# A change to a kernel

A Trainium2 kernel in Tile. Each change is traced through the code before it is run; then its result is given, and at the end why.

## The inputs

From the reference program:

~~~python
D_MODEL = 1024
BATCH = 1
SEQ = 1024
DEPTH = 1
POOL_WINDOWS = (2, 4, 8, 16)
POOL_GROUPS = len(POOL_WINDOWS)
POOL_WIDTH = D_MODEL // 2
POOL_GROUP_DIM = POOL_WIDTH // POOL_GROUPS
HEAD_DIM = 64
N_Q_HEADS = D_MODEL // 128
N_KV_HEADS = 2
Q_PER_KV = N_Q_HEADS // N_KV_HEADS
ATTN_WIDTH = N_Q_HEADS * HEAD_DIM
KV_WIDTH = N_KV_HEADS * HEAD_DIM
WINDOW = 128
BLOCK = WINDOW
ROPE_THETA = 10000.0
N_BRANCHES = 2
IN_COLS = POOL_WIDTH + ATTN_WIDTH + 2 * KV_WIDTH + N_BRANCHES * D_MODEL
SPLITS = (POOL_WIDTH, POOL_WIDTH + ATTN_WIDTH, POOL_WIDTH + ATTN_WIDTH + KV_WIDTH,
          POOL_WIDTH + ATTN_WIDTH + 2 * KV_WIDTH)
N_GROUPS = 4
EXPERTS_PER_GROUP = 8
N_EXPERTS = N_GROUPS * EXPERTS_PER_GROUP
TOP_K = 2
D_EXPERT = D_MODEL // 2
MOE_BLOCK = 128
ALPHA = (2 * DEPTH) ** 0.25
BETA = (8 * DEPTH) ** -0.25
LN_EPS = 1e-5
kernel_name = "hybrid_pool_bandattn_hiermoe_encoder"
_drawn_inputs = setup_inputs
def setup_inputs(seed: int = 0) -> dict:
    key = jax.random.key(seed)
    ks = jax.random.split(key, 24)
    n = jax.random.normal
    f32 = jnp.float32
    C = POOL_GROUP_DIM
    return {
        "x": n(ks[0], (BATCH, SEQ, D_MODEL), f32),
        "w_in": n(ks[1], (DEPTH, D_MODEL, IN_COLS), f32) * D_MODEL ** -0.5,
        "b_in": 0.02 * n(ks[2], (DEPTH, IN_COLS), f32),
        "w_pool_mix": n(ks[3], (DEPTH, POOL_GROUPS, C, C), f32) * C ** -0.5,
        "b_pool_mix": 0.02 * n(ks[4], (DEPTH, POOL_GROUPS, C), f32),
        "pool_scale": 1.0 + 0.1 * n(ks[5], (DEPTH, POOL_WIDTH), f32),
        "attn_sink": 0.5 * n(ks[6], (DEPTH, N_Q_HEADS), f32),
        "w_pool_br": n(ks[7], (DEPTH, POOL_WIDTH, D_MODEL), f32) * POOL_WIDTH ** -0.5,
        "w_attn_br": n(ks[8], (DEPTH, ATTN_WIDTH, D_MODEL), f32) * ATTN_WIDTH ** -0.5,
        "w_o": n(ks[9], (DEPTH, D_MODEL, D_MODEL), f32) * D_MODEL ** -0.5 * BETA,
        "ln1_g": 1.0 + 0.02 * n(ks[10], (DEPTH, D_MODEL), f32),
        "ln1_b": 0.02 * n(ks[11], (DEPTH, D_MODEL), f32),
        "w_router_group": n(ks[12], (DEPTH, D_MODEL, N_GROUPS), f32) * D_MODEL ** -0.5,
        "b_router_group": 0.01 * n(ks[13], (DEPTH, N_GROUPS), f32),
        "w_router_expert": n(ks[14], (DEPTH, D_MODEL, N_EXPERTS), f32) * D_MODEL ** -0.5,
        "b_router_expert": 0.01 * n(ks[15], (DEPTH, N_EXPERTS), f32),
        "w_gate": n(ks[16], (DEPTH, N_EXPERTS, D_MODEL, D_EXPERT), f32) * D_MODEL ** -0.5,
        "w_up": n(ks[17], (DEPTH, N_EXPERTS, D_MODEL, D_EXPERT), f32) * D_MODEL ** -0.5,
        "w_down": n(ks[18], (DEPTH, N_EXPERTS, D_EXPERT, D_MODEL), f32) * D_EXPERT ** -0.5 * BETA,
        "ln2_g": 1.0 + 0.02 * n(ks[19], (DEPTH, D_MODEL), f32),
        "ln2_b": 0.02 * n(ks[20], (DEPTH, D_MODEL), f32),
    }
def setup_inputs(seed=0):
    import zlib
    import numpy as np
    out = dict(_drawn_inputs(seed))
    spreads = {}
    factors = {'b_in': 5.678,
     'b_pool_mix': 5.576,
     'attn_sink': 29.696,
     'b_router_group': 28.661,
     'b_router_expert': 23.646,
     'ln2_g': 8.05,
     'ln2_b': 8.368}
    for name, (base, spread) in spreads.items():
        noise = np.random.default_rng([zlib.crc32(name.encode()), seed]).standard_normal(out[name].shape)
        drawn = base * np.exp(spread * noise) if base else spread * noise
        out[name] = __import__('jax').numpy.asarray(drawn.astype(out[name].dtype))
    for name, factor in factors.items():
        out[name] = (out[name] * factor).astype(out[name].dtype)
    return out
~~~

## The kernel

This version passes the check below. Parts that the changes do not touch are left out, as marked.

~~~python
import math
from contextlib import ExitStack
import numpy as np
import concourse.bass as bass
import concourse.tile as tile
from concourse import mybir
from concourse.bass import ds
from concourse._compat import with_exitstack
F32 = mybir.dt.float32
F32R = mybir.dt.float32r
BF = mybir.dt.bfloat16
I32 = mybir.dt.int32
AF = mybir.ActivationFunctionType
ALU = mybir.AluOpType
AX = mybir.AxisListType
PSUM = bass.MemoryType.PSUM
DRAM = bass.MemoryType.DRAM
S = 1024
D = 1024
NT = S // 128
KT = D // 128
HD = 64
NH = 8
NKV = 2
NG = 4
EPG = 8
NE = 32
DE = 512
ALPHA = 2.0 ** 0.25
EPS = 1e-5
OVF_MAX = 32
FIXED = 4
NV = NE - FIXED
CAPS = [128] * 7 + [96] * 9 + [64] * 12
RANKS = S + 128
NBIG = 20
def f(ap):
    return ap.bitcast(F32)
# ... lines 39 to 45 left out
):
# ... lines 47 to 56 left out
    const = ctx.enter_context(tc.tile_pool(name="const", bufs=1))
    big = ctx.enter_context(tc.tile_pool(name="big", bufs=NBIG))
    dram = ctx.enter_context(tc.tile_pool(name="dram", bufs=1, space=DRAM))
    ctx.enter_context(tc.manual_schedule())
    def bigtile(shape, dt, name):
        return big.tile(shape, dt, name=name, tag="b")
    def bcast(ap, n, parts=128):
        return bass.AP(tensor=ap.tensor, offset=ap.offset, ap=[[0, parts], [1, n]])
    x1d = dram.tile([S + 128, D], F32, name="x1d")
    accd = dram.tile([S + 128, D], F32, name="accd")
    tabd = dram.tile([RANKS * NE, 2], I32, name="tabd")
    ident = const.tile([128, 128], F32, name="ident")
    identb = const.tile([128, 128], BF, name="identb")
    maskb = const.tile([128, 2, 128], BF, name="maskb")
    sinkb = const.tile([128, NH], F32, name="sinkb")
    nsinkb = const.tile([128, NH], F32, name="nsinkb")
    def split(hi, lo, src):
        act.activation(hi, src, AF.Copy)
        dve.tensor_sub(lo, src, f(hi))
    def split_new(name, raw):
        hi, lo = [bigtile(list(raw.shape), F32R, name + a) for a in "hl"]
        split(hi, lo, raw)
        return hi, lo
    def mm3(ps, lhs, rhs, first, last):
        (lh, ll), (rh, rl) = lhs, rhs
        pe.matmul(ps, lh, rh, start=first, stop=False)
        pe.matmul(ps, lh, rl, start=False, stop=False)
        pe.matmul(ps, ll, rh, start=False, stop=last)
    HALF = [slice(0, 512), slice(512, 1024)]
    xh = [bigtile([128, 2, S], F32R, f"xh{j}") for j in range(4)]
    xl = [bigtile([128, 2, S], F32R, f"xl{j}") for j in range(4)]
    def xpair(k, sl):
        return xh[k // 2][:, k % 2, sl], xl[k // 2][:, k % 2, sl]
    pa = ExitStack()
    attc = pa.enter_context(tc.tile_pool(name="attc", bufs=1, reuse_waits="tile"))
    attp = pa.enter_context(tc.tile_pool(name="attw", bufs=1, reuse_waits="tile"))
    pap = pa.enter_context(tc.tile_pool(name="pap", bufs=1, space=PSUM, reuse_waits="tile"))
    xs = [bigtile([128, 2, D], F32, f"x{j}") for j in range(4)]
    def load_x(i):
        sp.dma_start(xs[i // 2][:, i % 2, :], x[i * 128:(i + 1) * 128])
# ... lines 97 to 103 left out
    bq = attc.tile([128, 768], F32, name="bq")
    sp.dma_start(bq, bcast(b_in[512:1280], 768))
    rope = attc.tile([128, NT, 2, HD], F32, name="rope")
# ... lines 107 to 109 left out
    maskf = attp.tile([128, 2, 128], F32, name="maskf", tag="pl", bufs=3)
    sp.dma_start(maskf, c_mask)
    sp.dma_start(sinkb, bcast(attn_sink, NH))
    bch = const.tile([128, 20], F32, name="bch")
# ... lines 114 to 120 left out
    def transpose_x(i):
        for kk in range(2):
            tag, bufs = (("s", 2), (f"pT{i % 2}", 1))[kk]
            ps = pap.tile([128, 4, 128], F32, name="xT", tag=tag, bufs=bufs)
            for c in range(4):
                k = 4 * kk + c
                pe.transpose(ps[:, c, :], xs[i // 2][:, i % 2, k * 128:(k + 1) * 128], ident)
            for c in range(2):
                j = 2 * kk + c
                split(xh[j][:, :, i * 128:(i + 1) * 128], xl[j][:, :, i * 128:(i + 1) * 128],
                      ps[:, 2 * c:2 * c + 2, :])
    def rope_apply(t, i, n, tmp):
        tv = t.rearrange("p (h a d) -> p h a d", h=n, a=2)
        sv = tmp.rearrange("p (h a d) -> p h a d", h=n, a=2)
        th = t.rearrange("p (h d) -> p h d", h=n)
        for a in range(2):
            pool.tensor_mul(sv[:, :, a, :], tv[:, :, 1 - a, :],
                            rope[:, i, 1, a * 32:(a + 1) * 32][:, None, :].to_broadcast([128, n, 32]))
        pool.tensor_mul(th, th, rope[:, i, 0, :][:, None, :].to_broadcast([128, n, HD]))
        pool.tensor_add(t, t, tmp)
    KV, KD = {}, {}
    def kv_proj(i):
        ps = pap.tile([128, 256], F32, name="kvp", tag="mt"[i % 2])
        for k in range(KT):
            mm3(ps, xpair(k, slice(i * 128, (i + 1) * 128)), (wkvh[:, k, :], wkvl[:, k, :]),
                k == 0, k == KT - 1)
        kv = attp.tile([128, 256], F32, name="kv", bufs=2)
        dve.tensor_add(kv, ps, bq[:, 512:768])
        tmp = attp.tile([128, 128], F32, name="ktmp", tag="tmpa")
        rope_apply(kv[:, 0:128], i, NKV, tmp)
        KV[i] = kv
    def kv_split(i):
        kv = KV[i]
        for h in range(NKV):
            split(vS[0][:, i, h, h * 64:(h + 1) * 64], vS[1][:, i, h, h * 64:(h + 1) * 64],
                  kv[:, 128 + h * 64:128 + (h + 1) * 64])
        kd = attp.tile([128, 2, NKV, 2, HD], F32R, name="kd", tag="ph", bufs=3)
        krv = kv[:, 0:128].rearrange("p (h d) -> p h d", h=NKV)
        for r in range(2):
            act.activation(kd[:, 0, :, r, :], krv, AF.Copy)
        for r in range(2):
            dve.tensor_sub(kd[:, 1, :, r, :], krv, f(kd[:, 0, :, r, :]))
        KD[i] = kd
    def k_transpose(i):
        ps = pap.tile([128, 2, NKV, 128], F32, name="kTp", tag="o")
        for a in range(2):
            for h in range(NKV):
                pe.transpose(ps[:, a, h, :], f(KD[i][:, a, h].rearrange("p r d -> p (r d)")), ident)
        for a in range(2):
            act.activation(kT[a][:, :, i * 128:(i + 1) * 128], ps[:, a], AF.Copy)
# ... lines 171 to 179 left out
    QS, QH, QP = {}, {}, {}
    def q_proj(i, k):
        if k == 0:
            QP[i] = pap.tile([128, 512], F32, name="qp", tag="m")
        mm3(QP[i], xpair(k, slice(i * 128, (i + 1) * 128)),
            (wqh[k // 4][:, k % 4, :], wql[k // 4][:, k % 4, :]), k == 0, k == KT - 1)
        if k == KT - 1:
            q = attp.tile([128, 512], F32, name="q")
            dve.tensor_add(q, QP[i], bq[:, 0:512])
            tmp = attp.tile([128, 512], F32, name="qtmp", tag="tmpa")
            rope_apply(q, i, NH, tmp)
            QP[i] = q
    def q_split(i):
        qh = attp.tile([128, NH, 2, HD], F32R, name="qh")
        split(qh[:, :, 0, :], qh[:, :, 1, :], QP[i].rearrange("p (h d) -> p h d", h=NH))
        QH[i] = qh
    def q_transpose(i, hh):
        if hh == 0:
            QS[i] = attp.tile([128, NH, 128], F32R, name="qs", bufs=2)
        ps = pap.tile([128, 4, 128], F32, name="qTp", tag="t")
        for c in range(4):
            h = 4 * hh + c
            pe.transpose(ps[:, c, :], f(QH[i][:, h].rearrange("p r d -> p (r d)")), ident)
        act.activation(QS[i][:, 4 * hh:4 * hh + 4, :], ps, AF.Copy)
    SC, PR, ST, PT, OP, RS = {}, {}, {}, {}, {}, {}
    def krange(b):
        return max(b - 1, 0), min(b + 1, NT - 1)
    def score(n):
        b, h = divmod(n, NH)
# ... lines 209 to 211 left out
        ps = pap.tile([128, 384], F32, name="sc", tag="s", bufs=2)
# ... lines 213 to 219 left out
        if h == 0:
            ST[b] = attp.tile([128, 4, NH], F32, name="st", bufs=3)
        st = ST[b]
        dve.tensor_reduce(st[:, 0, h:h + 1], ps[:, :nk * 128], axis=AX.X, op=ALU.max)
        dve.scalar_tensor_tensor(st[:, 1, h:h + 1], st[:, 0, h:h + 1], -(HD ** -0.5), nsinkb[:, h:h + 1],
                                 op0=ALU.mult, op1=ALU.min)
        SC[n] = ps
    def exps(n):
        b, h = divmod(n, NH)
        k0, k1 = krange(b)
        nk = k1 - k0 + 1
        ps, st = SC[n], ST[b]
        p = attp.tile([128, 384], F32, name="p", bufs=2)
        act.activation(p[:, :nk * 128], ps[:, :nk * 128], AF.Exp, bias=st[:, 1, h:h + 1],
                       scale=HD ** -0.5, accum_out=st[:, 2, h:h + 1])
        PR[n] = p
    def p_transpose(n):
        b, h = divmod(n, NH)
        g = h % 4
        k0, k1 = krange(b)
        for kt in range(k1 - k0 + 1):
            if g == 0:
                PT[kt] = pap.tile([128, 4, 128], F32, name="pT", tag=f"pT{kt}")
            pe.transpose(PT[kt][:, g, :], PR[n][:, kt * 128:(kt + 1) * 128], ident)
    PS = {}
    def pv_evac(b, kv):
        k0, k1 = krange(b)
        for kt in range(k1 - k0 + 1):
            ph = attp.tile([128, 4, 128], F32R, name="ph", bufs=3)
            pl = attp.tile([128, 4, 128], F32R, name="pl", bufs=3)
            split(ph, pl, PT[kt])
            PS[b, kv, kt] = ph, pl
    def pv(b, kv, kt):
        k0, k1 = krange(b)
        if kt > k1 - k0:
            return
        if kv == 0 and kt == 0:
            OP[b] = pap.tile([128, 512], F32, name="op", tag="o")
        ph, pl = PS[b, kv, kt]
        mm3(OP[b], (vS[0][:, k0 + kt, kv, :], vS[1][:, k0 + kt, kv, :]),
            (ph.rearrange("p g q -> p (g q)"), pl.rearrange("p g q -> p (g q)")),
            kv == 0 and kt == 0, kv == 1 and kt == k1 - k0)
    def norm_a(b):
        st = ST[b]
        dve.tensor_add(st[:, 3, :], sinkb, st[:, 1, :])
        act.activation(st[:, 3, :], st[:, 3, :], AF.Exp)
    def norm_b(b):
        st = ST[b]
        dve.tensor_add(st[:, 3, :], st[:, 3, :], st[:, 2, :])
        dve.reciprocal(st[:, 3, :], st[:, 3, :])
        rx = attp.tile([128, 4, 2, HD], F32, name="rx", tag="kv", bufs=2)
        act.activation(rx, st[:, 3, :].rearrange("p (k g) -> p g k", k=2)[:, :, :, None].to_broadcast(
            [128, 4, 2, HD]), AF.Copy)
        RS[b] = rx
    def r_transpose(b):
        rp = pap.tile([128, 4, 128], F32, name="rp", tag="t")
        for g in range(4):
            pe.transpose(rp[:, g, :], RS[b][:, g].rearrange("p k d -> p (k d)"), ident)
        rs = attp.tile([128, 512], F32, name="rs", tag="kv", bufs=2)
        act.activation(rs, rp.rearrange("p g q -> p (g q)"), AF.Copy)
        RS[b] = rs
    def o_evac(b):
        o = attp.tile([128, 4, 128], F32, name="o", tag="tmpa")
        dve.tensor_mul(o.rearrange("p g q -> p (g q)"), OP[b], RS[b])
        for j in range(2):
            split(oh[j][:, :, b * 128:(b + 1) * 128], ol[j][:, :, b * 128:(b + 1) * 128],
                  o[:, 2 * j:2 * j + 2, :])
    wqh, wql = [None, None], [None, None]
    def wq_split(h, part):
        if part == 0:
            wqh[h], wql[h] = [bigtile([128, 4, 512], F32R, f"wq{a}{h}") for a in "hl"]
        sl = slice(2 * part, 2 * part + 2)
        split(wqh[h][:, sl], wql[h][:, sl], wq[h][:, sl])
# ... lines 293 to 317 left out
    LA = 2
# ... lines 319 to 322 left out
    WH = {}
    def w_prefetch(key, c0, pool_):
        raw = pool_.tile([128, KT, 128], F32, name="wraw", tag="b" if pool_ is big else "wraw")
        sp.dma_start(raw, w_in[:, c0:c0 + 128].rearrange("(k p) c -> p k c", p=128))
        WH[key] = raw
    def hl_split(key, hl=None):
        if hl is None:
            hl = bigtile([128, 2, KT, 128], F32R, "ghl")
        split(hl[:, 0], hl[:, 1], WH[key])
        WH[key] = hl
    graw, GF = [None], [None]
    def gate_fill(half, k):
        if k == 0:
            GF[0] = pap.tile([128, 512], F32, name="gf", tag="m")
        hl = WH["g", 0]
        mm3(GF[0], (hl[:, 0, k, :], hl[:, 1, k, :]), xpair(k, HALF[half]), k == 0, k == KT - 1)
        if k == KT - 1:
            act.activation(graw[0][:, half, :], GF[0], AF.Identity, bias=bch[:, 12:13])
    N = NT * NH
# ... lines 342 to 384 left out
    gp = pb.enter_context(tc.tile_pool(name="gp", bufs=1, reuse_waits="tile"))
    gpp = pb.enter_context(tc.tile_pool(name="gpp", bufs=2, space=PSUM, reuse_waits="tile"))
    pmb = gp.tile([128, 2, 4], F32, name="pmb")
    sp.dma_start(pmb[:, 0], b_pool_mix.rearrange("g p -> p g"))
    sp.dma_start(pmb[:, 1], pool_scale.rearrange("(g p) -> p g", p=128))
    cnt = gp.tile([128, 4, 16], F32, name="cnt")
    sp.dma_start(cnt, bass.AP(tensor=c_cnt.tensor, offset=c_cnt.offset, ap=[[0, 128], [1, 64]]))
    mg = {}
    def br_prefetch(s):
# ... lines 394 to 396 left out
        raw = gp.tile([128, 4, 128], F32, name="braw")
        if kind == "a":
            for h in range(NKV):
                sp.dma_start(raw[h * 64:(h + 1) * 64],
                             w_attn_br[h * 256:(h + 1) * 256, j * 128:(j + 1) * 128].rearrange(
                                 "(g p) c -> p g c", p=64))
        else:
            sp.dma_start(raw, w_pool_br[:, j * 128:(j + 1) * 128].rearrange("(g p) c -> p g c", p=128))
        WH["b", s] = raw
    def br_split(s):
        hl_split(("b", s), gp.tile([128, 2, 4, 128], F32R, name="bhl", bufs=2))
    def channels(key, half):
        ps = gpp.tile([128, 512], F32, name="gps", bufs=3)
        hl = WH[key]
        for k in range(KT):
            mm3(ps, (hl[:, 0, k, :], hl[:, 1, k, :]), xpair(k, HALF[half]), k == 0, k == KT - 1)
        return ps
    def branch(key, act_hi, act_lo, half):
        ps = gpp.tile([128, 512], F32, name="yps", bufs=3)
        hl = WH[key]
        for g in range(4):
            mm3(ps, (hl[:, 0, g, :], hl[:, 1, g, :]),
                (act_hi[g // 2][:, g % 2, HALF[half]], act_lo[g // 2][:, g % 2, HALF[half]]),
                g == 0, g == 3)
        return ps
    UORD = (3, 2, 1, 0)
    steps = [("a", j) for j in range(8)] + [("u", j) for j in UORD] + [("p", j) for j in range(8)]
    def prefetch(s):
        kind, j = steps[s]
        w_prefetch(("g", s), {"a": 1280 + 1024, "p": 1280, "u": 0}[kind] + j * 128, gp)
    P = {}
    def pool_setup():
        raw = gp.tile([128, 4, 128], F32, name="mraw", tag="braw")
        sp.dma_start(raw, w_pool_mix.rearrange("g c d -> c g d"))
        WH["mix"] = raw
        hl_split("mix", gp.tile([128, 2, 4, 128], F32R, name="mhl"))
        P["h"] = [bigtile([128, 2, S], F32R, f"ph{j}") for j in range(2)]
        P["l"] = [bigtile([128, 2, S], F32R, f"pl{j}") for j in range(2)]
    W2 = S + 16
    def pool_window(j):
# ... lines 437 to 440 left out
        for s in range(j + 1):
            dst = gp.tile([128, W2], F32, name="wsum", bufs=2)
            a, b_ = (1, 0) if s == 0 else (d // 2, d // 2)
            lo, hi = lo + a, hi - b_
            dve.tensor_add(dst[:, lo:hi], src[:, lo - a:hi - a], src[:, lo + b_:hi + b_])
            src = dst
            d *= 2
        pooled = gp.tile([128, S], F32, name="pooled")
        dve.scalar_tensor_tensor(pooled, src[:, 8:8 + S], 1.0 / w, u[:, 8:8 + S],
                                 op0=ALU.mult, op1=ALU.subtract)
        e = gp.tile([128, 16], F32, name="edge")
# ... lines 452 to 459 left out
    def pool_mix(j):
        hl, mix = P["pooled", j], WH["mix"]
        m = gp.tile([128, S], F32, name="pooled")
        for half in range(2):
            ps = gpp.tile([128, 512], F32, name="yps", bufs=3)
            mm3(ps, (mix[:, 0, j, :], mix[:, 1, j, :]), (hl[:, 0, HALF[half]], hl[:, 1, HALF[half]]),
                True, True)
            dve.tensor_scalar(m[:, HALF[half]], ps, pmb[:, 0, j:j + 1], pmb[:, 1, j:j + 1],
                              op0=ALU.add, op1=ALU.mult)
        split(P["h"][j // 2][:, j % 2], P["l"][j // 2][:, j % 2], m)
    SG = {}
    def project(s):
        kind, j = steps[s]
        last = s + 1 == len(steps)
        if kind == "u":
            dst = gp.tile([128, W2], F32, name="u")
# ... lines 476 to 479 left out
        else:
            dst = gp.tile([128, S], F32, name="sig", bufs=2)
            fn, bcol = AF.Sigmoid, 4 + (8 if kind == "a" else 0) + j
            SG[s] = dst
        for half in range(2):
# ... lines 485 to 489 left out
            if half == 0:
                if not last:
                    hl_split(("g", s + 1))
                if kind != "u":
                    br_split(s)
    def combine(s):
# ... lines 496 to 503 left out
        for half in range(2):
            yps = branch(("b", s), oh if kind == "a" else P["h"], ol if kind == "a" else P["l"], half)
            if kind == "p":
                dve.tensor_mul(sig[:, HALF[half]], yps, sig[:, HALF[half]])
            for q in range(2):
                m = mg[2 * half + q][:, j, :]
                sq = sig[:, half * 512 + q * 256:half * 512 + (q + 1) * 256]
                if kind == "a":
                    dve.tensor_mul(m, yps[:, q * 256:(q + 1) * 256], sq)
                else:
                    dve.tensor_add(m, m, sq)
    wo, woh, wol = [], [], []
    def load_wo(j):
        wo.append(bigtile([128, 2, D], F32, f"wo{j}"))
        sp.dma_start(wo[j], w_o[j * 256:(j + 1) * 256].rearrange("(k p) c -> p k c", p=128))
    tri = const.tile([128, 2, 128], BF, name="tri")
    pay = const.tile([128, NT, 2, 2], I32, name="pay")
    ovc = const.tile([128, 8, NE], F32, name="ovc")
    ordc = const.tile([128, 3 * NV], F32, name="ordc")
    crow = const.tile([128, 1], F32, name="crow")
    ahot = const.tile([128, NT, NE], BF, name="ahot")
# ... lines 525 to 540 left out
    br_split(0)
    for s in range(len(steps)):
        if 0 < s < len(steps) - 1:
            prefetch(s + 1)
        if s:
# ... lines 546 to 548 left out
        if s == 8:
            pool_setup()
        if s == len(steps) - 2:
            load_wo(0)
            load_wo(1)
# ... lines 554 to 560 left out
    def split_wo(j):
        hi, lo = split_new(f"wo{j}", wo[j])
        woh.append(hi)
        wol.append(lo)
    split_wo(0)
    split_wo(1)
    MS = {}
    def m_split(i, k0=0, k1=KT):
        if i not in MS:
            MS[i] = bigtile([128, 2, KT, 128], F32R, "mhl")
        hl = MS[i]
        src = mg[i // 2][:, k0:k1, (i % 2) * 128:(i % 2) * 128 + 128]
        act.activation(hl[:, 0, k0:k1], src, AF.Copy)
        (dve if i == 0 else pool).tensor_sub(hl[:, 1, k0:k1], src, f(hl[:, 0, k0:k1]))
    m_split(0, 0, 7)
    combine(len(steps) - 1)
    m_split(0, 7, 8)
    split_wo(2)
# ... lines 579 to 581 left out
    rp_ = pc.enter_context(tc.tile_pool(name="rp", bufs=1, reuse_waits="tile"))
    rpp = pc.enter_context(tc.tile_pool(name="rpp", bufs=2, space=PSUM, reuse_waits="tile"))
    ln_gb = rp_.tile([128, 2, D], F32, name="ln_gb")
    ln_g, ln_b = ln_gb[:, 0], ln_gb[:, 1]
    wr = rp_.tile([128, KT, 36], F32, name="wr")
    sp.dma_start(wr[:, :, 0:4], w_rg.rearrange("(k p) c -> p k c", p=128))
    sp.dma_start(wr[:, :, 4:36], w_re.rearrange("(k p) c -> p k c", p=128))
    br = rp_.tile([128, 36], F32, name="br")
    sp.dma_start(br[:, 0:4], bcast(b_rg, 4))
    sp.dma_start(br[:, 4:36], bcast(b_re, 32))
    rc = rp_.tile([128, 48], F32, name="rc")
# ... lines 593 to 596 left out
    def rstd_of(r, v, t):
        ti = t.bitcast(I32)
        dve.tensor_scalar(ti, v.bitcast(I32), 1, None, op0=ALU.logical_shift_right)
        dve.tensor_scalar(r.bitcast(I32), ti, -1.0, float(0x5F3759DF), op0=ALU.mult, op1=ALU.add)
        for _ in range(3):
            dve.scalar_tensor_tensor(t, r, v, r, op0=ALU.mult, op1=ALU.mult)
            dve.tensor_scalar(t, t, -0.5, 1.5, op0=ALU.mult, op1=ALU.add)
            dve.tensor_mul(r, r, t)
    XR, Z, X1 = {}, {}, {}
    def load_xr(i):
        XR[i] = rp_.tile([128, D], F32, name="xr", bufs=2)
        sp.dma_start(XR[i], x[i * 128:(i + 1) * 128])
    def out_proj(i, k0, k1):
        hl = MS[i]
        if k0 == 0:
            Z[i] = [rpp.tile([128, 512], F32, name="z", bufs=4) for _ in range(2)]
        for k in range(k0, k1):
            for half in range(2):
                mm3(Z[i][half], (hl[:, 0, k, :], hl[:, 1, k, :]),
                    (woh[k // 2][:, k % 2, HALF[half]], wol[k // 2][:, k % 2, HALF[half]]),
                    k == 0, k == KT - 1)
    def norm1(i):
        xr = XR[i]
        r = rp_.tile([128, D], F32, name="r")
        st = rp_.tile([128, 2, 6], F32, name="bnst", bufs=2)
        for half in range(2):
            dve.scalar_tensor_tensor(r[:, HALF[half]], xr[:, HALF[half]], ALPHA, Z[i][half],
                                     op0=ALU.mult, op1=ALU.add)
            dve.bn_stats(st[:, half, :], r[:, HALF[half]])
        mv = rp_.tile([128, 8], F32, name="mv", bufs=2)
        dve.bn_aggr(mv[:, 0:2], st)
        dve.tensor_scalar(mv[:, 1:2], mv[:, 1:2], EPS, None, op0=ALU.add)
        rstd_of(mv[:, 2:3], mv[:, 1:2], mv[:, 3:4])
        x1 = rp_.tile([128, D], F32, name="x1", bufs=2)
        if i == NT - 1:
            for half in range(2):
                sl = HALF[half]
                dve.tensor_scalar(x1[:, sl], r[:, sl], mv[:, 0:1], mv[:, 2:3], op0=ALU.subtract,
                                  op1=ALU.mult)
                dve.tensor_mul(x1[:, sl], x1[:, sl], ln_g[:, sl])
                dve.tensor_add(x1[:, sl], x1[:, sl], ln_b[:, sl])
        else:
            dve.scalar_tensor_tensor(mv[:, 4:5], mv[:, 0:1], -1.0, mv[:, 2:3], op0=ALU.mult, op1=ALU.mult)
            act.activation(x1, r, AF.Identity, scale=mv[:, 2:3], bias=mv[:, 4:5])
            dve.tensor_mul(x1, x1, ln_g)
            dve.tensor_add(x1, x1, ln_b)
        X1[i] = x1
    def store1(i):
        x1 = X1[i]
        sp.dma_start(x1d[i * 128:(i + 1) * 128], x1)
        acc = rp_.tile([128, D], F32, name="acc", bufs=1)
        act.activation(acc, x1, AF.Copy, scale=ALPHA)
        sp.dma_start(accd[i * 128:(i + 1) * 128], acc)
    lg = rp_.tile([128, NT, 36], F32, name="lg")
    XT1, LP = {}, {}
    def x1_transpose(i):
        XT1[i] = rp_.tile([128, KT, 128], F32, name="x1T")
        for kk in range(2):
            ps = rpp.tile([128, 4, 128], F32, name="x1Tp", bufs=2)
            for c in range(4):
                k = 4 * kk + c
                pe.transpose(ps[:, c, :], X1[i][:, k * 128:(k + 1) * 128], ident)
            act.activation(XT1[i][:, 4 * kk:4 * kk + 4, :], ps, AF.Copy)
    def logits(i):
        LP[i] = rpp.tile([128, 36], F32, name="lp", bufs=1)
        for k in range(KT):
            pe.matmul(LP[i], XT1[i][:, k, :], wr[:, k, :], start=(k == 0), stop=(k == KT - 1))
    def logits_add(i):
        dve.tensor_add(lg[:, i, :], LP[i], br)
    RT = {}
    def bc(ap, shape):
        return ap.to_broadcast(shape)
    def route_a(t0, n):
        G = lg[:, t0:t0 + n, 0:4]
        E = lg[:, t0:t0 + n, 4:36].rearrange("p t (g e) -> p t g e", g=NG)
        w = rp_.tile([128, 12, 2], F32, name="rw", bufs=1)
        o = rp_.tile([128, 8, 2, 8], F32, name="ro", bufs=1)
        v = [w[:, q, 0:n] for q in range(12)]
        o4 = [o[:, q, 0:n, 0:4] for q in range(3)]
        o8 = [o[:, q, 0:n, :] for q in range(3, 8)]
        s4, s8 = [128, n, 4], [128, n, 8]
        def col(t, s):
            return t[:, :, None].to_broadcast(s)
        def row(t, s):
            return t[:, None, :].to_broadcast(s)
        def first(d, rev, scr, m, hot, s):
            dve.scalar_tensor_tensor(scr, d, 0.0, row(rev, s), op0=ALU.is_ge, op1=ALU.mult)
            dve.tensor_reduce(m, scr, axis=AX.X, op=ALU.max)
            dve.tensor_tensor(hot, scr, col(m, s), op=ALU.is_equal)
        d4, c4, hg = o4
        d8, c8, sel, h1, h2 = o8
        dve.tensor_reduce(v[0], G, axis=AX.X, op=ALU.max)
        dve.tensor_sub(d4, G, col(v[0], s4))
        first(d4, rev4, c4, v[1], hg, s4)
        act.activation(d4, d4, AF.Exp)
        em = rp_.tile([128, 2, NG, EPG], F32, name="em", tag="em1")[:, 0:n]
        dve.tensor_mul(em, E, hg[:, :, :, None].to_broadcast([128, n, NG, EPG]))
        dve.tensor_reduce(sel, em.rearrange("p t g e -> p t e g"), axis=AX.X, op=ALU.add)
        dve.tensor_reduce(v[2], d4, axis=AX.X, op=ALU.add)
        dve.tensor_reduce(v[3], sel, axis=AX.X, op=ALU.max)
        dve.tensor_sub(d8, sel, col(v[3], s8))
        first(d8, rev8, c8, v[4], h1, s8)
        dve.scalar_tensor_tensor(sel, h1, -3.0e38, sel, op0=ALU.mult, op1=ALU.add)
        dve.tensor_reduce(v[5], sel, axis=AX.X, op=ALU.max)
        dve.tensor_sub(d8, sel, col(v[5], s8))
        dve.tensor_sub(v[6], v[5], v[3])
        act.activation(v[7], v[6], AF.Exp)
        first(d8, rev8, c8, v[8], h2, s8)
        a = rp_.tile([128, 2, 2, NG, EPG], F32, name="ah", bufs=1)[:, :, 0:n]
        for c, h in ((0, h1), (1, h2)):
            dve.tensor_mul(a[:, c], hg[:, :, :, None].to_broadcast([128, n, NG, EPG]),
                           h[:, :, None, :].to_broadcast([128, n, NG, EPG]))
        av = a.rearrange("p c t g e -> p c t (g e)")
        dve.tensor_add(ahot[:, t0:t0 + n, :], av[:, 0], av[:, 1])
        dve.scalar_tensor_tensor(v[9], v[7], 1.0, v[2], op0=ALU.add, op1=ALU.mult)
        dve.reciprocal(v[9], v[9])
        dve.tensor_copy(pay[:, t0:t0 + n, 0, 1].bitcast(F32), v[9])
        dve.tensor_mul(pay[:, t0:t0 + n, 1, 1].bitcast(F32), v[7], v[9])
        RT[t0] = av
    def rank(t0, n):
        rk = rpp.tile([128, 2, NE], F32, name="rk", bufs=1)
        for q in range(n):
            i = t0 + q
            for t in range(i):
                pe.matmul(rk[:, q, :], tri[:, 1, :], ahot[:, t, :], start=(t == 0), stop=False)
            pe.matmul(rk[:, q, :], tri[:, 0, :], ahot[:, i, :], start=(i == 0), stop=True)
        RT[t0] = rk, RT[t0]
    def route_b(t0, n):
        rk, av = RT[t0]
        m = rp_.tile([128, 2, NE], F32, name="rm", tag="em1")[:, 0:n]
        dve.tensor_add(m, rk, eio[:, None, :].to_broadcast([128, n, NE]))
        idf = rp_.tile([128, 2, 2], F32, name="idf")
        for c in range(2):
            dve.tensor_mul(av[:, c], av[:, c], m)
            dve.tensor_reduce(idf[:, c, 0:n], av[:, c], axis=AX.X, op=ALU.add)
        idx = rp_.tile([128, 2, 2], I32, name="idx", bufs=2)
        dve.tensor_copy(idx[:, :, 0:n], idf[:, :, 0:n])
        for q in range(n):
            for c in range(2):
                pool.memset(spacer, 0.0)
                st = pool.indirect_dma_start(
                    out=tabd, out_offset=bass.IndirectOffsetOnAxis(ap=idx[:, c, q:q + 1], axis=0),
                    in_=pay[:, t0 + q, c, :], in_offset=None)
                for prev in SCAT:
                    tc.declare_no_dep(st.ins, prev.ins, reason="each row has one writer")
                SCAT.append(st)
    SCAT = []
    spacer = rp_.tile([1, 1], F32, name="spacer")
    RANK = {FIXED + q: r for q, r in enumerate(list(range(1, 7)) + [0] + list(range(7, NV)))}
    TWICE = next(p for p in RANK if RANK[p] == 0)
    ROWS = {p: CAPS[RANK[p]] if p in RANK else 128 for p in range(NE)}
    ROWS["v"] = ROWS["o"] = 128
    EXP = {p: p for p in range(FIXED)}
    BLOCKS = []
    for p in range(NE):
        BLOCKS.append((p, p))
        if p == TWICE:
            BLOCKS.append(("v", p))
    SEQ, prev = [], None
    for b, p in BLOCKS:
        SEQ += [(b, p, c) for c in range(4)] + ([prev + (4,), prev + (5,)] if prev else [])
        prev = b, p
    SEQ += [prev + (4,), prev + (5,)]
    LOADS = []
    for b, p, c in SEQ:
        if (p, c) not in LOADS:
            LOADS.append((p, c))
    W = {}
    def load_chunk(key, e):
        b, c = key
        t = bigtile([128, 2, D] if c > 3 else [128, 4, DE], F32, "we")
        if c < 4:
            src = (w_gate, w_up)[c // 2][e].rearrange("(k p) c -> p k c", p=128)[:, 4 * (c % 2):4 * (c % 2) + 4, :]
        else:
            src = w_down[e].rearrange("(k p) c -> p k c", p=128)[:, 2 * (c - 4):2 * (c - 4) + 2, :]
        sp.dma_start(t, src)
        W[key] = t
    loaded = [0]
    def load_to(n):
        while loaded[0] < min(n, len(LOADS)):
            key = LOADS[loaded[0]]
            expert(key[0])
            load_chunk(key, EXP[key[0]])
            loaded[0] += 1
    def expert(p):
        if p not in EXP:
            EXP[p] = nc.values_load(perm[0:1, RANK[p]:RANK[p] + 1], engines=[mybir.EngineType.SP], min_val=FIXED,
                                    max_val=NE - 1)
    load_xr(0)
    for i in range(NT):
        if i + 1 < NT:
            load_xr(i + 1)
            m_split(i + 1)
        load_to({0: 6, 2: 7, 4: 8, 6: 9}.get(i, 0))
        if i in (4, 6):
            route_a(i - 4, 2)
        out_proj(i, 0, 2)
        if i > 1:
            logits(i - 2)
            logits_add(i - 2)
        out_proj(i, 2, KT)
        if i in (4, 6):
            rank(i - 4, 2)
        if i:
            store1(i - 1)
            x1_transpose(i - 1)
        norm1(i)
        if i in (4, 6):
            route_b(i - 4, 2)
    load_to(15)
    logits(NT - 2)
    logits_add(NT - 2)
    x1_transpose(NT - 1)
    logits(NT - 1)
    logits_add(NT - 1)
    store1(NT - 1)
    for t0, n in ((4, 2), (6, 2)):
        route_a(t0, n)
        rank(t0, n)
        route_b(t0, n)
    tabv = tabd.rearrange("(r e) c -> r e c", e=NE)
    slots = const.tile([128, FIXED, 2], I32, name="slots")
    sp.dma_start(slots, tabv[0:128, 0:FIXED, :])
    cn = rpp.tile([128, NE], F32, name="cn", tag="lp", bufs=1)
    for t in range(NT):
        pe.matmul(cn, tri[:, 1, :], ahot[:, t, :], start=(t == 0), stop=(t == NT - 1))
    cnf = const.tile([128, NE], F32, name="cnf")
    dve.tensor_copy(cnf, cn)
    pc.close()
    pd = ExitStack()
    mp = pd.enter_context(tc.tile_pool(name="mp", bufs=2, reuse_waits="tile"))
    mpp = pd.enter_context(tc.tile_pool(name="mpp", bufs=1, space=PSUM, reuse_waits="tile"))
    perm = const.tile([128, NV], I32, name="perm")
    novi = const.tile([128, 1], I32, name="novi")
    def order():
        sq = [128, NV, NV]
        key = mp.tile([128, NV], F32, name="key", bufs=1)
        dve.tensor_add(key, cnf[:, FIXED:], ordc[:, 0:NV])
        m = mp.tile(sq, F32, name="osq", tag="y")
        dve.tensor_tensor(m, key[:, None, :].to_broadcast(sq), key[:, :, None].to_broadcast(sq), op=ALU.is_gt)
        rk = mp.tile([128, NV], F32, name="rk", bufs=1)
        dve.tensor_reduce(rk, m, axis=AX.X, op=ALU.add)
        dve.tensor_tensor(m, rk[:, None, :].to_broadcast(sq), ordc[:, 2 * NV:, None].to_broadcast(sq),
                          op=ALU.is_equal)
        dve.tensor_mul(m, m, ordc[:, None, NV:2 * NV].to_broadcast(sq))
        dve.tensor_reduce(key, m, axis=AX.X, op=ALU.add)
        dve.tensor_copy(perm, key)
        OV["rk"] = rk
    OV = {}
    def overflow_setup():
        rk = OV["rk"]
        cap = mp.tile([128, NE], F32, name="cap", bufs=1)
        t = mp.tile([128, NV], F32, name="capt", bufs=1)
        pool.memset(cap[:, :FIXED], float(NE * ROWS[0]))
        pool.memset(cap[:, FIXED:], float(NE * CAPS[-1]))
        steps_ = [(q, CAPS[q - 1] - CAPS[q]) for q in range(1, NV) if CAPS[q - 1] != CAPS[q]] + [(1, ROWS["v"])]
        for q, d in steps_:
            dve.tensor_scalar(t, rk, float(q), float(NE * d), op0=ALU.is_lt, op1=ALU.mult)
            dve.tensor_add(cap[:, FIXED:], cap[:, FIXED:], t)
        ct = mp.tile([128, NE], F32, name="ct", bufs=1)
        dve.tensor_add(ct, cnf, ovc[:, 0, :])
        sh = [128, 8, NE]
        dve.tensor_add(ovc, ovc, cap[:, None, :].to_broadcast(sh))
        val = mp.tile(sh, F32, name="val", bufs=1)
        dve.tensor_tensor(val, ovc, ct[:, None, :].to_broadcast(sh), op=ALU.is_lt)
        pos = mp.tile([128, 8 * NE], F32, name="pos", bufs=1)
        vflat = val.rearrange("p j e -> p (j e)")
        dve.tensor_tensor_scan(pos, vflat, vflat, 0.0, op0=ALU.add, op1=ALU.bypass)
        dve.tensor_copy(novi, pos[:, 8 * NE - 1:])
        dve.tensor_mul(pos, pos, vflat)
        ctr = mp.tile([128, 1], F32, name="ctr", bufs=1)
        pool.memset(ctr, 1.0)
        OV.update(pos=pos, val=vflat, ctr=ctr)
    def overflow_next():
        v = mp.tile([128, 1], F32, name="ov", bufs=1)
        e = mp.tile([128, 1], I32, name="oe", bufs=1)
        ix = mp.tile([128, 1], I32, name="oix", bufs=1)
        dve.scalar_tensor_tensor(OV["val"], OV["pos"], OV["ctr"], ovc.rearrange("p j e -> p (j e)"),
                                 op0=ALU.is_equal, op1=ALU.mult, accum_out=v)
        dve.tensor_scalar(OV["ctr"], OV["ctr"], 1.0, None, op0=ALU.add)
        dve.tensor_copy(e, v)
        dve.tensor_scalar(e, e, NE - 1, None, op0=ALU.bitwise_and)
        dve.tensor_scalar(v, v, crow, None, op0=ALU.add)
        dve.tensor_copy(ix, v)
        return e, ix
    GA = 3
    XIN, XT, H, HT, IDX, WS = {}, {}, {}, {}, {}, {}
    def place(b, p):
        if p < FIXED:
            IDX[b] = slots[:, p, :]
            return
        expert(p)
        r0, n = (128 if b == "v" else 0), ROWS[b]
        IDX[b] = mp.tile([128, 2], I32, name="psl", bufs=8)
        sp.dma_start(IDX[b][:n], tabv[r0:r0 + n, ds(EXP[p], 1), :].rearrange("r o c -> r (o c)"))
    def gather(b):
        n = ROWS[b]
        XIN[b] = mp.tile([128, D], F32, name="xin", bufs=GA)
        pool.indirect_dma_start(out=XIN[b][:n], out_offset=None, in_=x1d,
                                in_offset=bass.IndirectOffsetOnAxis(ap=IDX[b][:n, 0:1], axis=0))
    def x_transpose(b):
        n = ROWS[b]
        XT[b] = mp.tile([128, 2, KT, 128], F32R, name="xinT", bufs=1)
        for kk in range(2):
            ps = mpp.tile([128, 4, 128], F32, name="xtp", bufs=2)
            for c in range(4):
                k = 4 * kk + c
                pe.transpose(ps[:, c, :n], XIN[b][:n, k * 128:(k + 1) * 128], ident[:n, :n])
            split(XT[b][:, 0, 4 * kk:4 * kk + 4, :n], XT[b][:, 1, 4 * kk:4 * kk + 4, :n], ps[:, :, :n])
    def w_split(key):
        WS[key] = split_new("we", W[key])
    GU, YP, YS = {}, {}, {}
    def chunk(b, p, c):
        wh, wl = WS[p, c]
        n = ROWS[b]
        if c < 4:
            t = c // 2
            if c % 2 == 0:
                GU[b, t] = mpp.tile([128, DE], F32, name=("gate", "up")[t])
            for k in range(4):
                kk = 4 * (c % 2) + k
                mm3(GU[b, t][:n], (XT[b][:, 0, kk, :n], XT[b][:, 1, kk, :n]), (wh[:, k, :], wl[:, k, :]),
                    kk == 0, kk == KT - 1)
        else:
            if c == 4:
                YP[b] = [mpp.tile([128, 512], F32, name="yp", bufs=2) for _ in range(2)]
            for k in range(2):
                kk = 2 * (c - 4) + k
                for half in range(2):
                    mm3(YP[b][half][:n], (HT[b][:, 0, kk, :n], HT[b][:, 1, kk, :n]),
                        (wh[:, k, HALF[half]], wl[:, k, HALF[half]]), kk == 0, kk == 3)
    def hidden(b):
        n = ROWS[b]
        sg = mp.tile([128, DE], F32, name="sg", bufs=1)
        act.activation(sg[:n], GU[b, 0][:n], AF.Silu)
        H[b] = mp.tile([128, DE], F32, name="h", bufs=1)
        dve.tensor_mul(H[b][:n], GU[b, 1][:n], sg[:n])
    def h_transpose(b):
        n = ROWS[b]
        ps = mpp.tile([128, 4, 128], F32, name="htp")
        for c in range(4):
            pe.transpose(ps[:, c, :n], H[b][:n, c * 128:(c + 1) * 128], ident[:n, :n])
        HT[b] = mp.tile([128, 2, 4, 128], F32R, name="hT")
        split(HT[b][:, 0, :, :n], HT[b][:, 1, :, :n], ps[:, :, :n])
    def finish(b):
        n = ROWS[b]
        y = mp.tile([128, D], F32, name="y")
        for half in range(2):
            act.activation(y[:n, HALF[half]], YP[b][half][:n], AF.Copy, scale=IDX[b][:n, 1:2].bitcast(F32))
        pool.indirect_dma_start(out=accd, out_offset=bass.IndirectOffsetOnAxis(ap=IDX[b][:n, 0:1], axis=0),
                                in_=y[:n], in_offset=None, compute_op=ALU.add)
    DEPTH, AHEAD, PLACE = 14, 3, 6
    for q in range(2):
        place(*BLOCKS[q])
        gather(BLOCKS[q][0])
    for q in range(AHEAD):
        w_split(LOADS[q])
    x_transpose(0)
    order()
    NB = len(BLOCKS)
    ORD = {b: q for q, (b, p) in enumerate(BLOCKS)}
    for q in range(2, PLACE):
        place(*BLOCKS[q])
    for q in range(2, GA):
        gather(BLOCKS[q][0])
    done = 0
    for b, p, c in SEQ:
        q = LOADS.index((p, c))
        if q == done:
            if q + AHEAD < len(LOADS):
                w_split(LOADS[q + AHEAD])
            done += 1
            load_to(q + DEPTH)
        chunk(b, p, c)
        o = ORD[b]
        nxt = [t[0] for t in BLOCKS[o + 1:o + 1 + GA]] + [None] * GA
        if c == 3:
            hidden(b)
            if nxt[0] is not None:
                x_transpose(nxt[0])
            if o == 0:
                h_transpose(b)
            if o + PLACE < NB:
                place(*BLOCKS[o + PLACE])
            if nxt[GA - 1] is not None:
                gather(nxt[GA - 1])
            if o == 1:
                overflow_setup()
        if c == 5:
            finish(b)
            if nxt[0] is not None:
                h_transpose(nxt[0])
    ln_gb2 = bigtile([128, 2, D], F32, "ln_gb2")
    ln_g2, ln_b2 = ln_gb2[:, 0], ln_gb2[:, 1]
    sp.dma_start(ln_g2, bcast(ln2_g, D))
    sp.dma_start(ln_b2, bcast(ln2_b, D))
    epst = const.tile([128, 1], F32, name="epst")
    pool.memset(epst, EPS)
    nov = nc.values_load(novi[0:1, 0:1], min_val=0, max_val=OVF_MAX)
    with tc.For_i(0, nov, 1):
        e, ix = overflow_next()
        ev = nc.values_load(e[0:1, 0:1], engines=[mybir.EngineType.SP], min_val=0, max_val=NE - 1)
        for c in range(6):
            load_chunk(("o", c), ev)
        IDX["o"] = mp.tile([128, 2], I32, name="psl", bufs=8)
        pool.indirect_dma_start(out=IDX["o"], out_offset=None, in_=tabd,
                                in_offset=bass.IndirectOffsetOnAxis(ap=ix, axis=0))
        gather("o")
        x_transpose("o")
        for c in range(4):
            w_split(("o", c))
            chunk("o", "o", c)
        hidden("o")
        h_transpose("o")
        for c in (4, 5):
            w_split(("o", c))
            chunk("o", "o", c)
        finish("o")
    pd.close()
    lp2 = ctx.enter_context(tc.tile_pool(name="lp2", bufs=2, reuse_waits="tile"))
    R = {}
    for i in range(0, NT, 2):
        t = bigtile([128, 2, D], F32, "r2")
        for q in range(2):
            R[i + q] = t[:, q]
            sp.dma_start(R[i + q], accd[(i + q) * 128:(i + q + 1) * 128])
    def stats(i0):
        mv = lp2.tile([128, 2, 8], F32, name="mv2")
        st = lp2.tile([128, 2, 2, 6], F32, name="bnst2")
        for q in range(2):
            for c in range(2):
                dve.bn_stats(st[:, q, c, :], R[i0 + q][:, HALF[c]])
            dve.bn_aggr(mv[:, q, 0:2], st[:, q])
        v, r, t, u = mv[:, :, 1], mv[:, :, 2], mv[:, :, 3], mv[:, :, 4]
        act.activation(t, v, AF.Sqrt, bias=epst)
        dve.tensor_scalar(v, v, EPS, None, op0=ALU.add)
        dve.reciprocal(r, t)
        dve.tensor_mul(t, r, r)
        dve.tensor_mul(t, t, v)
        dve.tensor_scalar(t, t, -0.5, 1.5, op0=ALU.mult, op1=ALU.add)
        dve.tensor_mul(r, r, t)
        dve.scalar_tensor_tensor(u, mv[:, :, 0], -1.0, r, op0=ALU.mult, op1=ALU.mult)
        for q in range(2):
            act.activation(R[i0 + q], R[i0 + q], AF.Identity, scale=mv[:, q, 2:3], bias=mv[:, q, 4:5])
    def scale(i0):
        for q in range(2):
            i = i0 + q
            dve.tensor_mul(R[i], R[i], ln_g2)
            (dve if i == NT - 1 else pool).tensor_add(R[i], R[i], ln_b2)
            sp.dma_start(out[i * 128:(i + 1) * 128], R[i])
    for i0 in range(0, NT, 2):
        stats(i0)
        if i0:
            scale(i0 - 2)
    scale(NT - 2)
_INS = ['x', 'w_in', 'b_in', 'w_pool_mix', 'b_pool_mix', 'pool_scale', 'attn_sink', 'w_pool_br',
        'w_attn_br', 'w_o', 'ln1_g', 'ln1_b', 'w_router_group', 'b_router_group', 'w_router_expert',
        'b_router_expert', 'w_gate', 'w_up', 'w_down', 'ln2_g', 'ln2_b']
_OUTS = [((1, 1024, 1024), 'float32')]
def _constants():
    p = np.arange(128)
    f32 = np.float32
    c = {}
    c["c_ident"] = np.eye(128, dtype=f32)
    inv = (f32(10000.0) ** (-np.arange(0, HD, 2, dtype=f32) / f32(HD))).astype(f32)
    ang = np.arange(S, dtype=f32)[:, None] * inv[None, :]
    cos, sin = np.cos(ang).astype(f32), np.sin(ang).astype(f32)
    c["c_rope"] = np.stack([np.concatenate([cos, cos], 1), np.concatenate([-sin, sin], 1)], 1)
    mask = np.zeros((128, 2, 128), f32)
    mask[:, 0] = np.where(p[None, :] < p[:, None], f32(-1e30), f32(0))
    mask[:, 1] = np.where(p[None, :] > p[:, None], f32(-1e30), f32(0))
    c["c_mask"] = mask
    cnt = np.ones((4, 16), f32)
    for g in range(4):
        w = 2 << g
        for t in range(w // 2):
            cnt[g, t] = f32(1) / f32(t + w // 2)
        for n in range(w // 2 - 1):
            t = S - w // 2 + 1 + n
            cnt[g, 8 + n] = f32(1) / f32(S - (t - w // 2))
    c["c_cnt"] = cnt.reshape(-1)
    route = np.zeros(48, f32)
    route[0:4] = 4 - np.arange(4)
    route[4:12] = 8 - np.arange(8)
    route[12:44] = np.arange(32)
    c["c_route"] = route
    tri = np.zeros((128, 2, 128), f32)
    tri[:, 0] = np.where(p[:, None] < p[None, :], 32.0, 0.0)
    tri[:, 1] = 32.0
    c["c_tri"] = tri
    tab = np.zeros((RANKS, NE, 2), np.int32)
    tab[:, :, 0] = S + (np.arange(RANKS) % 128)[:, None]
    c["c_tab"] = tab.reshape(128, -1, 2)
    pay = np.zeros((128, NT, 2, 2), np.int32)
    pay[:, :, :, 0] = (p[:, None] + 128 * np.arange(NT)[None, :])[:, :, None]
    c["c_pay"] = pay
    ovf = (128 * NE * (np.arange(8) - 8)[:, None] + np.arange(NE)[None, :]).astype(f32)
    c["c_ovf"] = ovf.reshape(-1)
    r = np.arange(NV)
    c["c_ord"] = np.concatenate([NV - 1 - r, FIXED + r, r]).astype(f32)
    c["c_row"] = (S * NE + NE * p.astype(f32))[:, None].copy()
    return c
def kernel(**inputs):
    import concourse.bacc as _bacc
    import concourse.tile as _tile
    from concourse import mybir as _mybir
    from concourse.bass_utils import run_bass_kernel_spmd as _run
    nc = _bacc.Bacc("TRN2", target_bir_lowering=False, num_devices=1)
    arrays, args = {}, []
    given = {n: np.ascontiguousarray(inputs[n]) for n in _INS}
    given.update(_constants())
    for name, a in given.items():
        arrays[f"in_{name}_dram"] = a
        args.append(nc.dram_tensor(f"in_{name}_dram", a.shape, _mybir.dt.from_np(a.dtype), kind="ExternalInput").ap())
    for i, (shape, dtype) in enumerate(_OUTS):
        dt = _mybir.dt.from_np(np.dtype(dtype))
        args.append(nc.dram_tensor(f"out_{i}_dram", shape, dt, kind="ExternalOutput").ap())
    with _tile.TileContext(nc) as tc:
        kernel_body(tc, *args)
    r = _run(nc, [arrays], core_ids=[0])
    got = tuple(r.results[0][f"out_{i}_dram"] for i in range(len(_OUTS)))
    return got[0]
~~~

## The check

Each version is built for the chip and then run in the instruction-level simulator with its race detector on. The run must end, and the outputs must be finite and agree with the reference within bounds. A version can fail by a data race, a semaphore race, a deadlock, NaN or inf, wrong values, a read of memory that it has not written, or a refusal by the build. The simulator fills memory that was never written with NaN and refuses most reads of bytes that still belong to an earlier tile. Tile gives a tile its slot at its first write; tiles of one tag take their slots in the order in which the code first writes them, while other ready work may be reordered; a deadlock over slots is found when the kernel is built. The race detector takes semaphore waits and drains, with what follows from them, as order. Queue order serves between TensorE's matmuls and transposes, except in the row-tile case below; on another engine it does not order a compute instruction's write after an earlier compute instruction's read, whatever the distance. It also counts as data races, when nothing orders them, two engines on one PSUM bank and 32-partition quadrant, reads included; two matmuls from different row tiles of one tiling mode into one bank and quadrant; and two Pool instructions in which different Q7 cores both read or both write the same 16 partitions, the cores being counted from each operand's start partition. A wait on an engine's compute instruction covers its earlier compute instructions. Most reads of SBUF or PSUM bytes last written under another tensor's name are refused, padding included.

## Change 1, to the kernel above

~~~diff
--- before.py
+++ after.py
@@ -803,7 +803,7 @@
         norm1(i)
         if i in (4, 6):
             route_b(i - 4, 2)
-    load_to(15)
+    load_to(15+1)
     logits(NT - 2)
     logits_add(NT - 2)
     x1_transpose(NT - 1)
@@ -945,7 +945,7 @@
             act.activation(y[:n, HALF[half]], YP[b][half][:n], AF.Copy, scale=IDX[b][:n, 1:2].bitcast(F32))
         pool.indirect_dma_start(out=accd, out_offset=bass.IndirectOffsetOnAxis(ap=IDX[b][:n, 0:1], axis=0),
                                 in_=y[:n], in_offset=None, compute_op=ALU.add)
-    DEPTH, AHEAD, PLACE = 14, 3, 6
+    DEPTH, AHEAD, PLACE = 15, 3, 6
     for q in range(2):
         place(*BLOCKS[q])
         gather(BLOCKS[q][0])
~~~

### Trace

1. Hunk one: `load_to(15)` becomes `load_to(16)`, so one more raw expert chunk is DMAed into tag "b" of `big` (20 slots) before phase C ends. Hunk two: `DEPTH` 14 becomes 15, so `load_to(q + DEPTH)` runs one raw chunk further ahead on the same tag. No PSUM bank, shape or operand changes.

2. Sizes. `[128, 4, DE]` and `[128, 2, D]` in F32 are both 8 KiB per partition. The slots already exist, so SBUF does not grow. The extra DMA has the same form as its neighbours on SP.

3. Can 16 raws be placed in phase C? `woh`/`wol` hold 8 slots and `MS[7]` 1 until `out_proj(7)`. That work is earlier in code and needs no expert chunk. Afterwards 16 of 20 are taken. The late load may wait and then goes through. Its index is fixed too: loads 0 to 15 reach only experts below `FIXED`, so `perm` is not read before it exists. This place closes.

4. First splits. `w_split` of 0, 1, 2 takes two slots each and frees a raw each: 18, then 17; 19, then 18; 20, then 19. In the loop at q=0, split 3 asks for slots 20 and 21. Does this lock? `lo3` waits on a release by chunk 0. Chunk 0 needs `XT[0]`, pair 0 and a GU bank, all supplied before split 3. It runs, frees two slots, and split 3 follows. It is a delay only. `load_to(15)` at q=0 adds nothing.

5. A middle trip. Before split q+3 the raws are q+3..q+13, which is 11 (formerly 10). Pairs q..q+3 take 8. Peak 19, so it fits even before chunk q finishes.

6. The irregular place is the block "v". `TWICE` is the p with RANK 0: position 6 of the list, p = 10. `BLOCKS` has (10,10) then ("v",10), and `chunk` reads `WS[p, c]`, so both blocks read the same pairs. Let L be the load index of (10,0). Then L..L+3 are (10,0..3), L+4 and L+5 are (9,4) and (9,5), L+6 and L+7 are (10,4) and (10,5). `SEQ` reads 10:0..3, 9:4, 9:5, v:0..3. Pairs L..L+3 therefore stay live, 8 slots, until v's chunks, which PE reaches after (9,5).

7. Which allocations must precede v:0? Chunk (9,5) reads pair L+5, split at q=L+2. Earlier in tag order is `load_to(L+1+DEPTH)`. With the old 14, raws reach L+14. At the write of `lo` for L+5, let every possible earlier chunk finish, (9,4) included, so pair L+4 is free. Live: 8 held, 2 for L+5, raws L+5..L+14 = 10. Total 20, exactly `NBIG`.

8. The next split, L+6 at q=L+3, precedes `hidden(10)` and `x_transpose("v")` on ACT and DVE. PE can finish (9,4) and (9,5) meanwhile, since its transposes for v need only the two `xtp` buffers. Old count: 8 held, 2, raws L+6..L+15 = 10. Again 20. Split L+7 comes after v's transpose evacuation, so it may wait for v:0. The old depth closes with no spare slot.

9. New depth, same point as step 7: `load_to(L+16)` brings raws to L+15. Live at `lo` of L+5: 8 held, 2, raws L+5..L+15 = 11. Total 21 against 20. Who can release one? Raw L+5 goes only after this `lo` is written. The later raws go only at their own later splits, whose tiles follow in tag order. Pairs L..L+3 go only after v:0..3. In code order v:0 follows (9,5) on PE, which reads `lo` of L+5; and `XT["v"]` is written by DVE behind that same `lo`. The wait closes on itself.

10. Could v:0..3 overtake (9,4), (9,5) and the stalled split? That needs both PE and DVE to leave code order; the kernel calls `tc.manual_schedule()`. The Trainium skill's PSUM page gives VectorE a strict FIFO queue and TensorE matmuls in program order, so only a build-time reordering could rescue it. The exact fit of 20 in steps 7 and 8 is what code order allows.

11. The second hold, pairs L+6 and L+7 until v:4,5: at `lo` of L+11, chunks L+8..L+10 can be finished, leaving 4 held, 2, and 11 raws = 17. That fits.

12. Weighing: the added preload and ordinary trips hold. The doubled expert needs 21 slots of 20 with every release behind the blocked write. The forecast is a slot deadlock found at the build; the remaining doubt is whether the build reorders v's chunks ahead.

Verdict before the run: it deadlocks (chance of passing: 14 in 100).

### Result

The version deadlocked.

~~~text
DeadlockException: Deadlock detected!
Tile wel_7133 (needed by I-7135, InstTensorTensor from kernel.py::75) is waiting for a slot of tag 'b' of pool 'big' (bufs=20); all of that tag's slots are held by we_6832, we_6851, we_6904, we_6924, we_6956, we_6975, we_6993, we_7012, we_7065, we_7085, we_7117, weh_7008, weh_7061, weh_7081, weh_7113, weh_7132, wel_7009, wel_7062, wel_7082, wel_7114.
If the tiles on a line above must be live at the same time, raise bufs= for their tag or give some of them another tag.
  line 1114, in kernel: with _tile.TileContext(nc) as tc:
~~~

## Trying a fix

The message lists 20 held slots: eleven raws "we", five "weh", four "wel". `wel_7133` lacks the twenty-first. Step 9 names the right hold but stops one split too late. Four full pairs plus a new hi fit the split of L+4 at q = L+1: pairs L..L+3 stay for block "v" (8), the new pair takes 2, and `DEPTH` 15 made raws L+4..L+14 (11). Only v:0..3 release those pairs, and `XT["v"]` is evacuated behind this `lo`. Hunk two set it off. A repair must hold the raws back at q = L, L+1 and L+2, covering splits L+4, L+5 and L+6; cutting only there keeps the deeper prefetch elsewhere, and raising `NBIG` would cost 8 KiB per partition.

~~~diff
--- before.py
+++ after.py
@@ -967,5 +967,5 @@
                 w_split(LOADS[q + AHEAD])
             done += 1
-            load_to(q + DEPTH)
+            load_to(q + DEPTH - (p == TWICE and c < 3))
         chunk(b, p, c)
         o = ORD[b]
~~~

Splits L+4, L+5 and L+6 then count 8 + 2 + 10 = 20 slots, as before the change. At q = L+3 two raws are requested and one may wait, but `hidden(10)` and `x_transpose("v")` precede split L+7, so v:0..3 can run and release pairs. Ordinary trips peak at 19, and v:4,5 can release the second hold before split L+14. Space is unchanged. The remaining risk is a wait hidden behind this deadlock, which seems small. Chance of passing: 90 in 100.

The patched version passed the check.

The run bears out that holding back one raw at (10,0), (10,1) and (10,2) removes the deadlock, and no second fault showed behind it. The patched version was not run on a chip. The patch cures the fault for the check. It gives up the extra raw at those three entries; elsewhere `DEPTH` 15 stays. Hunk one passed only in company. A larger `NBIG` is another place, though whether SBUF has room for it is not shown.

## Why change 1 failed

The rule comes from the code and the build: a tag hands out slots in write order, and `bufs=NBIG` bounds what may be live together. A write may wait for a reader that comes later in the code, as the split of load 3 waits for chunk 0, but not when every reader that could free a slot itself needs that write, directly or through the order of an engine's queue. With `DEPTH` 14 the split of L+4 met 8 + 2 + 10 = 20 slots, an exact fit; those of L+5 and L+6 fit as exactly once (9,4) and (9,5) have run.

On a chip. The build stops while the instructions are being ordered, so no program exists and nothing reaches a chip.

The trace in hindsight. The forecast was right. Steps 6 to 9 decided it: the doubled expert holds four pairs, and 21 tiles meet 20 slots.

Step 9 is false in its location. "Live at `lo` of L+5: 8 held, 2, raws L+5..L+15 = 11" names a point never reached, since the `lo` of L+4 is already refused. The ids show it: 7008, 7061, 7081, 7113, 7132 have gaps 53, 20, 32, 19, which fit five consecutive splits, the widest gap after chunk (9,3).

Step 7 takes (9,4) as finished, which holds for the depth 14 it counts; step 9 carries that over to depth 15, where the split of L+4 does not go through. Step 10's doubt about v's chunks overtaking is settled: the build did not rescue the order. The preload in step 3 did not stop the build first.

To carry over. When a prefetch depth grows on a tag shared with tiles that stay live for a second use, count the slots at every split inside that longer hold, beginning with the first, and not only on an ordinary trip.
